# A change to a kernel

A Trainium2 kernel in Tile for eight cores. Each change is traced through the code before it is run; then its result is given, and at the end why.

## The inputs

From the reference program:

~~~python
D_MODEL = 2048
BATCH = 1
SEQ = 128
DEPTH = 2
DEC_BATCH = 1
DEC_SEQ = 256
PAST_LEN = 128
GRID_W = 64
EXPAND = 2
E_MIX = EXPAND * D_MODEL
E_A = E_MIX // 2
E_B = E_MIX - E_A
HEAD_DIM = 128
N_HEADS_A = E_A // HEAD_DIM
NA_ROWS = 8
NA_COLS = 16
NA_QB = 16
NA_KS = NA_QB + NA_COLS
SHORT_CONV = 3
E_C = E_MIX
CONF_CONV = 31
N_EVEN = (DEPTH + 1) // 2
N_ODD = DEPTH // 2
ALPHA = (2.0 * DEPTH) ** 0.25
BETA = (8.0 * DEPTH) ** -0.25
LN_EPS = 1e-5
NEG_BIG = -1e30
kernel_name = "hybrid_natten_shortconv_conformer_dit_step"
_drawn_inputs = setup_float32
def setup_float32(seed: int = 0) -> dict:
    key = jax.random.key(0)
    ks = jax.random.split(key, 24)
    f32 = jnp.float32
    nrm = lambda k, s: jax.random.normal(k, s, f32)
    return {
        "x_prompt": nrm(ks[0], (BATCH, SEQ, D_MODEL)),
        "x_sample": nrm(ks[1], (DEC_BATCH, DEC_SEQ, D_MODEL)),
        "cache_k": nrm(ks[2], (DEC_BATCH, N_EVEN, PAST_LEN, N_HEADS_A, HEAD_DIM)),
        "cache_v": nrm(ks[3], (DEC_BATCH, N_EVEN, PAST_LEN, N_HEADS_A, HEAD_DIM)),
        "c": nrm(ks[4], (DEC_BATCH, D_MODEL)),
        "c_ctx": nrm(ks[5], (D_MODEL,)),
        "w_ada": nrm(ks[6], (DEPTH, D_MODEL, 3 * D_MODEL)) * D_MODEL ** -0.5,
        "b_ada": nrm(ks[7], (DEPTH, 3 * D_MODEL)) * 0.01,
        "ln_g": 1.0 + 0.01 * nrm(ks[8], (DEPTH, D_MODEL)),
        "ln_b": 0.01 * nrm(ks[9], (DEPTH, D_MODEL)),
        "w_in_even": nrm(ks[10], (N_EVEN, D_MODEL, 4 * E_A + 4 * E_B)) * D_MODEL ** -0.5,
        "conv_short_w": nrm(ks[11], (N_EVEN, SHORT_CONV, E_B)) * SHORT_CONV ** -0.5,
        "rpb": 0.02 * nrm(ks[12], (N_EVEN, N_HEADS_A, 2 * NA_ROWS - 1, 2 * NA_COLS - 1)),
        "w_out_even": nrm(ks[13], (N_EVEN, E_MIX, D_MODEL)) * (E_MIX ** -0.5) * BETA,
        "w_in_odd": nrm(ks[14], (N_ODD, D_MODEL, 3 * E_C)) * D_MODEL ** -0.5,
        "conv_conf_w": nrm(ks[15], (N_ODD, CONF_CONV, E_C)) * CONF_CONV ** -0.5,
        "conv_conf_b": 0.01 * nrm(ks[16], (N_ODD, E_C)),
        "ln_conf_g": 1.0 + 0.01 * nrm(ks[17], (N_ODD, E_C)),
        "ln_conf_b": 0.01 * nrm(ks[18], (N_ODD, E_C)),
        "w_out_odd": nrm(ks[19], (N_ODD, E_C, D_MODEL)) * (E_C ** -0.5) * BETA,
    }
def setup_float32(seed=0):
    import zlib
    import numpy as np
    out = dict(_drawn_inputs(seed))
    spreads = {}
    factors = {'cache_k': 4.48,
     'cache_v': 4.059,
     'b_ada': 5.251,
     'ln_g': 12.908,
     'ln_b': 12.911,
     'rpb': 200.0,
     'conv_conf_b': 23.292,
     'ln_conf_g': 200.0,
     'ln_conf_b': 200.0}
    for name, (base, spread) in spreads.items():
        noise = np.random.default_rng([zlib.crc32(name.encode()), seed]).standard_normal(out[name].shape)
        drawn = base * np.exp(spread * noise) if base else spread * noise
        out[name] = __import__('jax').numpy.asarray(drawn.astype(out[name].dtype))
    for name, factor in factors.items():
        out[name] = (out[name] * factor).astype(out[name].dtype)
    return out
def setup_inputs():
    return {k: jnp.asarray(v).astype(jnp.bfloat16) for k, v in setup_float32(0).items()}
~~~

## The kernel

This version passes the check below. Parts that the changes do not touch are left out, as marked.

~~~python
import numpy as np
import concourse.bass as bass
from concourse import mybir
BF = mybir.dt.bfloat16
F32 = mybir.dt.float32
ALU = mybir.AluOpType
ACT = mybir.ActivationFunctionType
AX = mybir.AxisListType
GROUPS = [list(range(8))]
CORES = ("core_a", "core_b", "hbm")
ALPHA = 4.0 ** 0.25
EPS = 1e-5
NEG = -1e30
WARM = 6
def input_shard_spec():
    return {
        "cache_k": (None, None, None, CORES, None),
        "cache_v": (None, None, None, CORES, None),
        "rpb": (None, CORES, None, None),
        "conv_short_w": (None, None, CORES),
        "conv_conf_w": (None, None, CORES),
        "conv_conf_b": (None, CORES),
        "ln_conf_g": (None, CORES),
        "ln_conf_b": (None, CORES),
        "w_out_odd": (None, CORES, None),
    }
def _const_bf():
    ident = np.eye(128, dtype=np.float32)
    sel = np.zeros((128, 2, 32), np.float32)
    for i in range(2):
        for r in range(8):
            for p in range(16):
                sel[r * 16 + p, i, i * 16 + p] = 1.0
    rev = np.zeros((128, 128), np.float32)
    for l in range(2):
        for j in range(64):
            rev[l * 64 + j, l * 64 + 63 - j] = 1.0
    mask = np.zeros((128, 64), np.float32)
    for j in range(64):
        cq = 63 - j
        s = min(max(cq - 8, 0), 48)
        for ck in range(64):
            if not (s <= ck < s + 16):
                mask[j, ck] = NEG
    mask[64:] = mask[:64]
    ones = np.full((128, 1), 1.0 / 4096, np.float32)
    pick = np.zeros((128, 8), np.float32)
    for q in range(4):
        for st in range(2):
            pick[32 * q + st, 2 * q + st] = 1.0
    chan = np.kron(np.eye(32, dtype=np.float32), np.ones((4, 4), np.float32))
    back = np.zeros((128, 4, 32), np.float32)
    for c in range(32):
        for f in range(4):
            back[4 * c + 3 - f, f, c] = 1.0
    return np.concatenate(
        [ident, sel.reshape(128, 64), rev, mask, chan, back.reshape(128, 128), ones, pick], axis=1
    )
def _const_f32():
    avg = np.zeros((128, 128), np.float32)
    for a in range(128):
        for b in range(128):
            if a % 16 == b % 16:
                avg[a, b] = 1.0 / 2048
    return np.concatenate([avg, np.eye(128, dtype=np.float32)], axis=1)
def kernel(tc, ins, outs):
    nc = tc.nc
# ... lines 68 to 71 left out
    with ExitStack() as es:
        wp = es.enter_context(tc.tile_pool(name="w", bufs=6))
        w2 = es.enter_context(tc.tile_pool(name="w2", bufs=4))
        sb = es.enter_context(tc.tile_pool(name="sb", bufs=1))
        tp = es.enter_context(tc.tile_pool(name="tp", bufs=2))
        dr = es.enter_context(tc.tile_pool(name="dr", bufs=1, space=bass.MemoryType.DRAM))
        pm = es.enter_context(tc.tile_pool(name="pm", bufs=4, space=bass.MemoryType.PSUM))
        pa = es.enter_context(tc.tile_pool(name="pa", bufs=2, space=bass.MemoryType.PSUM))
        pt = es.enter_context(tc.tile_pool(name="pt", bufs=2, space=bass.MemoryType.PSUM))
        E_ = mybir.EngineType
        es.enter_context(tc.manual_schedule(engines={E_.PE, E_.SP, E_.Pool, E_.Activation, E_.DVE}))
        def psum_mm():
            return pm.tile([128, 512], F32, name="mm", tag="mm")
        def psum_aux():
            return pa.tile([128, 512], F32, name="aux", tag="aux")
        def psum_tr():
            return pt.tile([128, 1024], BF, name="tr", tag="tr")
        class Group:
            def __init__(self, dsts):
                self.cm = tc.collective(replica_groups=GROUPS, shared_outs=list(dsts), sems=len(dsts))
                self.cc = self.cm.__enter__()
                self.left = len(dsts)
                self.slots = list(zip(dsts, self.cc.sems))
            def reserve(self):
                return self.slots.pop(0)
            def send(self, src, slot=None, repeat=None, rearrange=None, sizes=None):
                dst, r = slot or self.reserve()
                n = self.cc.remote_dma_broadcast_einops(
                    dst, src, remote_sem=r, repeat=repeat, rearrange=rearrange, sizes=sizes
                )
                self.cc.wait_inc(r, n, acquire=[dst])
                self.left -= 1
                if not self.left:
                    self.cm.__exit__(None, None, None)
        grp = {}
        def dap(src, pattern, off=0):
            return bass.AP(src.tensor, src.offset + off, pattern)
        x_in = {"S": ins["x_sample"], "P": ins["x_prompt"]}
        TT = {"S": 256, "P": 128}
        CH = (("S", 0), ("S", 1), ("P", 0))
        crow = sb.tile([32, 128], BF, name="crow")
        nc.scalar.dma_start(out=crow[0:16, :], in_=ins["c"][:, :].rearrange("o (k p) -> (o k) p", p=128))
        nc.scalar.dma_start(out=crow[16:32, :], in_=ins["c_ctx"][:].rearrange("(k p) -> k p", p=128))
        cb = sb.tile([128, 649], BF, name="cb")
# ... lines 116 to 126 left out
        def load_half(t, src2d, start, h):
            nc.sync.dma_start(
                out=t[:, 8 * h : 8 * h + 8, :],
                in_=src2d[h * 1024 : h * 1024 + 1024, bass.ds(start, 256)].rearrange("(k p) c -> p k c", p=128),
            )
        def load_cols(t, src2d, start):
            nc.sync.dma_start(
                out=t[:], in_=src2d[:, bass.ds(start, 256)].rearrange("(k p) c -> p k c", p=128)
            )
        def wtile():
            return wp.tile([128, 16, 256], BF, name="w", tag="w")
        def w2tile():
            t = w2.tile([128, 4608], BF, name="w2", tag="w2")
            return t[:, 0:4096].rearrange("p (k c) -> p k c", k=16)
# ... lines 141 to 146 left out
        brow = sb.tile([12, 128], BF, name="brow")
# ... lines 148 to 150 left out
        for st, mt in (("P", 1), ("S", 2)):
            t = sb.tile([128, mt, 256], BF, name=f"xcol{st}")
            nc.sync.dma_start(out=t[:], in_=x_in[st][0, :, own].rearrange("(m p) c -> p m c", p=128))
            xcol[st] = t
        wseg = {"q": wtile(), "k": wtile()}
        load_cols(wseg["q"], we, pid * 256)
        mhalf = sb.tile([128, 4], F32, name="mhalf")
        nc.gpsimd.memset(mhalf[:], -0.5)
        epsr = sb.tile([128, 2], F32, name="epsr")
        nc.gpsimd.memset(epsr[:, 0:1], 0.0)
        nc.gpsimd.memset(epsr[:, 1:2], EPS)
        crow31 = sb.tile([124, 128], BF, name="crow31")
# ... lines 163 to 165 left out
        bconf = sb.tile([4, 128], BF, name="bconf")
        nc.gpsimd.dma_start(out=bconf[:], in_=ins["conv_conf_b"][0].rearrange("(j c) -> j c", j=4))
        hT = {}
        for st in ("P", "S"):
            hT[st] = sb.tile([128, TT[st] // 128, 8, 256], BF, name=f"hT{st}", tag=f"hT{st}")
        shg = sb.tile([128, 8, 4], F32, name="shg")
        grp["h"] = Group([hT["P"][:, 0], hT["S"][:, 0], hT["S"][:, 1], shg[:]])
        wpad = sb.tile([128, 4, 40], BF, name="wpad")
        nc.gpsimd.memset(wpad[:], 0.0)
        sel4 = sb.tile([128, 4, 4, 32, 4], BF, name="sel4")
# ... lines 176 to 179 left out
        for st in ("S", "P"):
            ups[st] = sb.tile([128, 2, TT[st] + 2], BF, name=f"up{st}")
            for e in (0, TT[st] + 1):
                nc.gpsimd.memset(ups[st][:, :, e : e + 1], 0.0)
        sc = sb.tile([128, 16, 32], BF, name="sc")
# ... lines 185 to 187 left out
        cT = sb.tile([128, 32], F32, name="cT")
        nc.vector.tensor_copy(cT[:], tps[:, 0:32])
        cth = sb.tile([128, 32], F32, name="cth")
        nc.scalar.activation(cth[:], cT[:], ACT.Tanh, scale=0.5)
        cs2 = sb.tile([128, 32], F32, name="cs2")
# ... lines 193 to 200 left out
        def ada_mm(l, q, ps, col, halves=(0, 1), js=(0, 1)):
            w = ada[l, q]
            for j in js:
                for kt in range(16):
                    nc.tensor.matmul(
                        ps[:, col + 2 * j : col + 2 * j + 2],
                        w[:, kt, j * 128 : j * 128 + 128],
                        sc[:, kt, 0:2],
                        start=kt == 0,
                        stop=kt == 15,
                    )
        def ada_out(l, q, ps, col, name, plus=0.0):
            t = sb.tile([128, 2, 2], F32, name=name)
            nc.vector.scalar_tensor_tensor(
                t[:],
                ps[:, col : col + 4].rearrange("p (j s) -> p j s", j=2),
                plus,
                bT[:, :, 3 * l + q : 3 * l + q + 1].broadcast_to([128, 2, 2]),
                ALU.add,
                ALU.add,
            )
            return t
        tps = psum_tr()
        nc.tensor.transpose(tps[:, 0:4], bconf[:], ident[0:4, 0:4])
        pTb = sb.tile([128, 4], BF, name="pTb")
        nc.vector.tensor_copy(pTb[:], tps[:, 0:4])
        nc.tensor.transpose(tps[:, 4:128], crow31[:], ident[0:124, 0:124])
        nc.vector.tensor_scalar(
            wpad[:, :, 4:35], tps[:, 4:128].rearrange("p (t k) -> p t k", t=4), 0.5, None, ALU.mult
        )
        wexp = sb.tile([128, 16, 36], BF, name="wexp")
        bph = sb.tile([128, 16], F32, name="bph")
        def spread4(i, f):
            return sel4[:, i, f].rearrange("p c f -> p (c f)")
        def conv_params(hf):
            ps = psum_aux()
            for n in range(8):
                g = 8 * hf + n
                for f in range(4):
                    nc.tensor.matmul(
                        ps[:, n * 36 : n * 36 + 36],
                        spread4(g % 4, f),
                        wpad[:, g // 4, f : f + 36],
                        start=f == 0,
                        stop=f == 3,
                    )
            if hf:
                for i in range(4):
                    for f in range(4):
                        nc.tensor.matmul(
                            ps[:, 288 + 4 * i : 292 + 4 * i], spread4(i, f), pTb[:], start=f == 0, stop=f == 3
                        )
                nc.vector.tensor_copy(
                    bph[:].rearrange("p (t i) -> p i t", t=4), ps[:, 288:304].rearrange("p (i t) -> p i t", i=4)
                )
            nc.vector.tensor_copy(
                wexp[:, 8 * hf : 8 * hf + 8, :], ps[:, 0:288].rearrange("p (g k) -> p g k", g=8)
            )
        def pe_warm(n):
            ps = psum_mm()
            for _ in range(n):
                nc.tensor.matmul(
                    ps[:], ident, sel4[:, 0].rearrange("p f c g -> p (f c g)"), start=True, stop=True
                )
        conv_params(0)
        xT = {}
        xTt = psum_tr()
        def x_trans(st):
            mt = TT[st] // 128
            xT[st] = xTt[:, 0:256] if st == "P" else xTt[:, 256:768]
            for m in range(mt):
                for j in range(2):
                    nc.tensor.transpose(
                        xT[st][:, (m * 2 + j) * 128 : (m * 2 + j) * 128 + 128],
                        xcol[st][:, m, j * 128 : j * 128 + 128],
                        ident,
                    )
        psA = psum_aux()
        ada_mm(0, 1, psA, 0)
        tps = psum_tr()
        nc.tensor.transpose(tps[:, 0:12], brow[:], ident[0:12, 0:12])
        bT = sb.tile([128, 2, 6], F32, name="bT")
        nc.vector.tensor_copy(bT[:].rearrange("p j q -> p (j q)"), tps[:, 0:12])
        x_trans("P")
        scale0 = ada_out(0, 1, psA, 0, "scale0", 1.0)
        x_trans("S")
        hloc = {}
        for st, ci in (("P", 1), ("S", 0)):
            mt = TT[st] // 128
            loc = sb.tile([128, mt, 2, 128], BF, name=f"hloc{st}")
            hloc[st] = loc
            for j in range(2):
                xv = xT[st][:, 0 : 256 * mt].rearrange("p (m j t) -> p m j t", m=mt, j=2)[:, :, j, :]
                if st == "P":
                    nc.vector.tensor_scalar(loc[:, :, j, :], xv, scale0[:, j, ci : ci + 1], None, ALU.mult)
                else:
                    nc.scalar.activation(loc[:, :, j, :], xv, ACT.Copy, scale=scale0[:, j, ci : ci + 1])
        conv_params(1)
        pe_warm(WARM)
        for st, m in (("P", 0), ("S", 0), ("S", 1)):
            grp["h"].send(hloc[st][:, m].rearrange("p j t -> p (j t)"), repeat="R p f -> S p R f")
        nc.gpsimd.memset(wseg["k"][0:1, 0, 0:1], 0.0)
        prow = sb.tile([14, 128], BF, name="prow")
        nc.gpsimd.dma_start(
            out=prow[0:6, :], in_=ins["conv_short_w"][0].rearrange("k (j c) -> j k c", j=2)
        )
        for n, k in enumerate(("ln_conf_g", "ln_conf_b")):
            nc.gpsimd.dma_start(
                out=prow[6 + 4 * n : 10 + 4 * n, :], in_=ins[k][0].rearrange("(j c) -> j c", j=4)
            )
        load_cols(wseg["k"], we, pid * 256 + 2048)
        ada[0, 0] = w2tile()
        load_cols(ada[0, 0], w_ada[0], pid * 256)
        wseg["v"] = wtile()
        load_cols(wseg["v"], we, pid * 256 + 2 * 2048)
        def load_seg(name, n):
            wseg[name] = wtile()
            load_cols(wseg[name], we, pid * 256 + n * 2048)
        def load_ada(l, q):
            ada[l, q] = w2tile()
            load_cols(ada[l, q], w_ada[l], pid * 256 + q * 2048)
        kc = sb.tile([128, 256], BF, name="kc")
        vc = sb.tile([128, 256], BF, name="vc")
        rpbT = sb.tile([128, 2, 7, 64], BF, name="rpbT")
        cf = sb.tile([128, 256], F32, name="cf")
        avg = cf[:, 0:128]
        xres = sb.tile([128, 3, 256], BF, name="xres")
        gb_t = sb.tile([128, 4, 256], BF, name="gb_t")
        def late_loads():
            load_cols(wseg["ga"], we, pid * 256 + 3 * 2048)
            nc.sync.dma_start(out=cb[:, 128:649], in_=cb_d[:, 128:649])
            nc.sync.dma_start(out=kc[:], in_=ins["cache_k"][0, 0].rearrange("l h d -> l (h d)"))
            nc.sync.dma_start(out=vc[:], in_=ins["cache_v"][0, 0].rearrange("l h d -> l (h d)"))
            rp = ins["rpb"]
            for h in range(2):
                src = rp[0, h]
                for l in range(2):
                    nc.sync.dma_start(
                        out=rpbT[64 * l : 64 * l + 64, h, :, :],
                        in_=bass.AP(
                            src.tensor, h * 465 + (4 - l) * 31 + 15 - 63, [[1, 64], [31, 7], [1, 64]]
                        ),
                    )
            nc.sync.dma_start(out=cf[:], in_=cf_d[:, :])
            load_ada(0, 2)
            load_ada(1, 0)
            load_seg("cg", 5)
            load_ada(1, 1)
            load_ada(1, 2)
            load_seg("xin", 6)
            load_seg("gb", 7)
            load_seg("bg", 4)
            for n, (st, m) in enumerate(CH):
                nc.sync.dma_start(
                    out=xres[:, n, :],
                    in_=x_in[st][0, bass.ds(pid * 16 + m * 128, 16), :].rearrange("p (b c) -> b p c", b=8),
                )
            for n, k in enumerate(("ln_g", "ln_b")):
                for l in range(2):
                    src = ins[k][l, :]
                    nc.sync.dma_start(
                        out=gb_t[:, 2 * n + l, :], in_=dap(src, [[256, 8], [0, 16], [1, 256]])
                    )
        def params():
            tps = psum_tr()
            nc.tensor.transpose(tps[:, 0:14], prow[:], ident[0:14, 0:14])
            pT = sb.tile([128, 14], F32, name="pT")
            nc.vector.tensor_copy(pT[:], tps[:, 0:14])
            pT2 = sb.tile([128, 8], F32, name="pT2")
            nc.vector.tensor_scalar(pT2[:], tps[:, 6:14], 0.5, None, ALU.mult)
            for h in range(2):
                nc.vector.tensor_tensor(
                    rpbT[:, h, :, :],
                    rpbT[:, h, :, :],
                    maskc.unsqueeze(1).broadcast_to([128, 7, 64]),
                    ALU.add,
                )
            tps = psum_tr()
            for h in range(2):
                nc.tensor.transpose(tps[:, h * 128 : h * 128 + 128], kc[:, h * 128 : h * 128 + 128], ident)
            kcT = sb.tile([128, 2, 128], BF, name="kcT")
            nc.vector.tensor_copy(kcT[:].rearrange("p h l -> p (h l)"), tps[:, 0:256])
            pT4 = sb.tile([128, 8], F32, name="pT4")
            nc.vector.tensor_scalar(pT4[:], pT2[:], 0.5, None, ALU.mult)
            return pT, pT2, pT4, kcT
        def h0(st, kt):
            return hT[st][:, :, kt // 2, (kt % 2) * 128 : (kt % 2) * 128 + 128]
        def proj(st, w, hk, mid=None, at=15):
            T = TT[st]
            ps = psum_mm()
            for j in range(2):
                for kt in range(16):
                    nc.tensor.matmul(
                        ps[:, j * T : j * T + T],
                        w[:, kt, j * 128 : j * 128 + 128],
                        hk(st, kt),
                        start=kt == 0,
                        stop=kt == 15,
                    )
                    if isinstance(mid, dict):
                        if j * 16 + kt in mid:
                            mid[j * 16 + kt]()
                    elif j * 16 + kt == at and mid:
                        mid()
            return ps[:, 0 : 2 * T].rearrange("p (j t) -> p j t", j=2)
        def act(st, name, dt=BF, shape=None, tag=None):
            T = TT[st]
            return sb.tile(shape or [128, 2, T], dt, name=f"{name}{st}", tag=f"{tag or name}{st}")
        E = {"S": {}, "P": {}}
        def raw(st, name, mid=None, at=15):
            if st == "P" or mid:
                E[st][name] = proj(st, wseg[name], h0, mid, at)
                return
            ps = psum_mm()
            for m in range(2):
                for j in range(2):
                    for kt in range(16):
                        nc.tensor.matmul(
                            ps[:, j * 256 + m * 128 : j * 256 + m * 128 + 128],
                            wseg[name][:, kt, j * 128 : j * 128 + 128],
                            hT[st][:, m, kt // 2, (kt % 2) * 128 : (kt % 2) * 128 + 128],
                            start=kt == 0,
# ... lines 423 to 425 left out
        def shift_send():
            psA = psum_aux()
            ada_mm(0, 0, psA, 0)
            shift0 = ada_out(0, 0, psA, 0, "shift0")
            grp["h"].send(shift0[:].rearrange("p j s -> p (j s)"), repeat="R p f -> S p R f")
            wseg["ga"] = wtile()
            nc.gpsimd.memset(wseg["ga"][0:1, 0, 0:1], 0.0)
        def shift_apply():
            sh = shg[:].rearrange("p r (j s) -> p (r j) s", j=2)
            shb = sb.tile([128, 16, 2], BF, name="shb")
            nc.vector.tensor_copy(shb[:], sh)
            for st, n, split in (("P", 1, 10), ("S", 0, 11)):
                for kt in range(16):
                    h = h0(st, kt)
                    if kt < split:
                        nc.vector.tensor_scalar(h, h, sh[:, kt, n : n + 1], None, ALU.add)
                    else:
                        nc.scalar.activation(h, h, ACT.Identity, bias=sh[:, kt, n : n + 1])
            ps = psum_aux()
            for n, name in enumerate(("q", "k")):
                for j in range(2):
                    for kt in range(16):
                        nc.tensor.matmul(
                            ps[:, 4 * n + 2 * j : 4 * n + 2 * j + 2],
                            wseg[name][:, kt, j * 128 : j * 128 + 128],
                            shb[:, kt, :],
                            start=kt == 0,
                            stop=kt == 15,
                        )
            bias = sb.tile([128, 2, 2, 2], F32, name="qkb")
            nc.vector.tensor_scalar(
                bias[:, 0].rearrange("p j s -> p (j s)"), ps[:, 0:4], 128.0**-0.5, None, ALU.mult
            )
            nc.vector.tensor_copy(bias[:, 1].rearrange("p j s -> p (j s)"), ps[:, 4:8])
            for st, n in (("P", 1), ("S", 0)):
                q = act(st, "q")
                k = act(st, "k")
                for j in range(2):
                    nc.scalar.activation(
                        q[:, j, :], E[st]["q"][:, j, :], ACT.Identity, bias=bias[:, 0, j, n : n + 1], scale=128.0**-0.5
                    )
                    nc.vector.tensor_scalar(
                        k[:, j, :], E[st]["k"][:, j, :], bias[:, 1, j, n : n + 1], None, ALU.add
                    )
                E[st]["q"] = q
                E[st]["k"] = k
        def do_v(st):
            mt = TT[st] // 128
            ps = pt.tile([128, 512], F32, name="trf", tag="tr") if st == "S" else psum_aux()
            for m in range(mt):
                for kt in range(16):
                    nc.tensor.matmul(
                        ps[:, m * 256 : m * 256 + 256],
                        hT[st][:, m, kt // 2, (kt % 2) * 128 : (kt % 2) * 128 + 128],
                        wseg["v"][:, kt, :],
                        start=kt == 0,
                        stop=kt == 15,
                    )
            E[st]["v"] = act(st, "v", shape=[128, mt, 256])
            nc.scalar.activation(
                E[st]["v"][:].rearrange("p m c -> p (m c)"), ps[:, 0 : mt * 256], ACT.Copy
            )
        def do_ga(st):
            ps = proj(st, wseg["ga"], h0)
            th = act(st, "th", F32)
            nc.scalar.activation(th[:], ps, ACT.Tanh, scale=0.5)
            E[st]["ga"] = act(st, "ga")
            nc.vector.scalar_tensor_tensor(E[st]["ga"][:], th[:], 1.0, ps, ALU.add, ALU.mult)
            E[st]["o"] = act(st, "o", shape=[128, 4, TT[st]])
        def do_cg(st):
            ps = proj(st, wseg["cg"], h0)
            E[st]["cg"] = act(st, "cg")
            nc.scalar.activation(E[st]["cg"][:], ps, ACT.Copy)
        def do_xin(st, mid=None):
            T = TT[st]
            ps = proj(st, wseg["xin"], h0, mid)
            up = ups[st]
            nc.vector.tensor_tensor(up[:, :, 1 : T + 1], ps, E[st]["cg"][:], ALU.mult)
        def do_cv(st):
            T = TT[st]
            up = ups[st]
            cv = act(st, "cv", F32)
            for j in range(2):
                nc.vector.tensor_scalar(
                    cv[:, j, :], up[:, j, 0:T], pT[:, 3 * j : 3 * j + 1], None, ALU.mult
                )
                for k in (1, 2):
                    nc.vector.scalar_tensor_tensor(
                        cv[:, j, :],
                        up[:, j, k : k + T],
                        pT[:, 3 * j + k : 3 * j + k + 1],
                        cv[:, j, :],
                        ALU.mult,
                        ALU.add,
                    )
            E[st]["cv"] = cv
        def do_gb(st, mid=None, at=15):
            E[st]["gbp"] = proj(st, wseg["gb"], h0, mid, at)
        def do_gbe(st):
            ps = E[st]["gbp"]
            cv = E[st]["cv"]
            th = act(st, "th", F32)
            nc.scalar.activation(th[:], ps, ACT.Tanh, scale=0.5)
            sg = act(st, "sg", F32)
            nc.vector.scalar_tensor_tensor(sg[:], th[:], 1.0, ps, ALU.add, ALU.mult)
            nc.vector.scalar_tensor_tensor(cv[:], sg[:], 0.5, cv[:], ALU.mult, ALU.mult)
        def do_bg(st):
            ps = proj(st, wseg["bg"], h0)
            nc.vector.tensor_tensor(E[st]["o"][:, 2:4, :], ps, E[st]["cv"][:], ALU.mult)
        A = {}
        def att_scores(st, h):
            nk = 3 if st == "S" else 1
            K = nk * 128
            e = E[st]
            for m in range(TT[st] // 128):
                ps = psum_aux()
                qm = e["q"][:, h, m * 128 : m * 128 + 128]
                if st == "S":
                    nc.tensor.matmul(
                        ps[:, 0:256],
                        rev,
                        rpbT[:, h, 3 - 2 * m : 7 - 2 * m, :].rearrange("p a b -> p (a b)"),
                        start=True,
                        stop=False,
                    )
                    nc.tensor.matmul(ps[:, 0:256], qm, e["k"][:, h, :], start=False, stop=True)
                    nc.tensor.matmul(ps[:, 256:384], qm, kcT[:, h, :], start=True, stop=True)
                else:
                    nc.tensor.matmul(ps[:, 0:128], qm, e["k"][:, h, :], start=True, stop=True)
                mx = tp.tile([128, 1], F32, name="mx")
                nc.vector.tensor_reduce(mx[:], ps[:, 0:K], axis=AX.X, op=ALU.max, negate=True)
                pe = tp.tile([128, 384], BF, name="pe")
                sm = tp.tile([128, 1], F32, name="sm")
                nc.scalar.activation(pe[:, 0:K], ps[:, 0:K], ACT.Exp, bias=mx[:], accum_out=sm[:])
                A[st, h, m] = pe, sm
        def att_probs(st, h):
            K = 384 if st == "S" else 128
            for m in range(TT[st] // 128):
                pe, sm = A[st, h, m]
                rc = tp.tile([128, 1], F32, name="rc")
                nc.vector.reciprocal(rc[:], sm[:])
                pn = tp.tile([128, 384], BF, name="pn")
                nc.vector.tensor_scalar(pn[:, 0:K], pe[:, 0:K], rc[:], None, ALU.mult)
                A[st, h, m] = pn
        def att_trans(st, h):
            nk = 3 if st == "S" else 1
            K = nk * 128
            pT_ = act(st, f"pT{h}", shape=[128, nk, TT[st]])
            A[st, h] = pT_
            for m in range(TT[st] // 128):
                tps = psum_tr()
                for b in range(nk):
                    nc.tensor.transpose(
                        tps[:, b * 128 : b * 128 + 128], A[st, h, m][:, b * 128 : b * 128 + 128], ident
                    )
                nc.vector.tensor_copy(
                    pT_[:, :, m * 128 : m * 128 + 128],
                    tps[:, 0:K].rearrange("p (b q) -> p b q", b=nk),
                )
        def att_pv(st, h):
            T = TT[st]
            nk = 3 if st == "S" else 1
            e = E[st]
            po = psum_aux()
            for b in range(nk):
                if b < T // 128:
                    vv = e["v"][:, b, h * 128 : h * 128 + 128]
                else:
                    vv = vc[:, h * 128 : h * 128 + 128]
                nc.tensor.matmul(po[:, 0:T], vv, A[st, h][:, b, :], start=b == 0, stop=b == nk - 1)
            nc.vector.scalar_tensor_tensor(
                e["o"][:, h, :], po[:, 0:T], 0.5, e["ga"][:, h, :], ALU.mult, ALU.mult
            )
        def wo_view(tiles):
            v = [t[:].rearrange("p a b -> p (a b)").rearrange("p (k c) -> p k c", k=2) for t in tiles]
            return lambda kt, jc: v[kt // 2][:, kt % 2, jc * 512 : jc * 512 + 512]
        def out_proj(o, tok, wo, group, mid=None, evac=(0, 1, 0, 1)):
            part = tp.tile([128, 2048], BF, name="part")
            slot = group.reserve()
            for jc in range(4):
                ps = psum_mm()
                out_mm(ps[:], o, tok, wo, jc, range(4))
                out_evac(part[:, jc * 512 : jc * 512 + 512], ps[:], evac[jc])
                if jc == 1 and mid:
                    mid()
            group.send(part[:], slot, rearrange="R (S p) f -> S (R p) f")
            return slot[0]
        def out_mm(dst, o, tok, wo, jc, kts, cols=slice(0, 512)):
            for kt in kts:
                nc.tensor.matmul(
                    dst, o[:, kt, tok : tok + 128], wo(kt, jc)[:, cols], start=kt == 0, stop=kt == 3
                )
        def out_evac(dst, ps, eng):
            if eng:
                nc.scalar.activation(dst, ps, ACT.Copy)
            else:
                nc.vector.tensor_copy(dst, ps)
        def out_late(o, tok, wo, group, mid=None, mid2=None):
            part = tp.tile([128, 2048], BF, name="part")
            slot = group.reserve()
            ps = [psum_mm() for _ in range(4)]
            for jc in range(4):
                out_mm(ps[jc][:], o, tok, wo, jc, (0, 1))
            if mid:
                mid()
            for jc in range(4):
                out_mm(ps[jc][:], o, tok, wo, jc, (2, 3))
                out_evac(part[:, jc * 512 : jc * 512 + 512], ps[jc][:], jc % 2)
                if jc == 2 and mid2:
                    mid2()
            group.send(part[:], slot, rearrange="R (S p) f -> S (R p) f")
            return slot[0]
        def out_last(o, tok, wo, group):
            part = tp.tile([128, 2048], BF, name="part")
# ... lines 640 to 652 left out
        def ln_sum(recv, gate, res):
            ps = psum_aux()
            for jc in range(4):
                for i in range(2):
                    nc.tensor.matmul(
                        ps[32 * jc : 32 * jc + 32, 0:256],
                        sel[:, i, :],
                        recv[:, jc * 512 + i * 256 : jc * 512 + i * 256 + 256],
                        start=i == 0,
                        stop=i == 1,
                        tile_position=(0, 32 * jc),
                    )
            z = tp.tile([128, 256], F32, name="z")
            s = tp.tile([128, 2], F32, name="s")
            nc.vector.tensor_tensor(z[:], ps[:, 0:256], gate, ALU.mult)
            nc.vector.scalar_tensor_tensor(
                z[:], res, ALPHA, z[:], ALU.mult, ALU.add, accum_out=s[:, 0:1]
            )
            zq = tp.tile([128, 256], F32, name="zq")
            nc.scalar.activation(zq[:], z[:], ACT.Square, accum_out=s[:, 1:2])
            return z, s
        def ln_stat(z, s):
            pst = psum_aux()
            nc.tensor.matmul(pst[:, 0:2], avg, s[:], start=True, stop=True)
            t = tp.tile([128, 4], F32, name="t")
            nc.vector.tensor_tensor(t[:, 0:2], pst[:, 0:2], epsr[:], ALU.add)
            nc.vector.scalar_tensor_tensor(
                t[:, 2:3], t[:, 0:1], t[:, 0:1], t[:, 1:2], ALU.mult, ALU.subtract, reverse1=True
            )
            nc.gpsimd.tensor_tensor(t[:, 3:4], t[:, 2:3], mhalf[:, 0:1], ALU.pow)
            return t
        def ln_apply(out, z, t, g, b):
            tmp = tp.tile([128, 256], F32, name="tmp")
            nc.vector.scalar_tensor_tensor(tmp[:], z[:], t[:, 0:1], g, ALU.subtract, ALU.mult)
            nc.vector.scalar_tensor_tensor(out, tmp[:], t[:, 3:4], b, ALU.mult, ALU.add)
        vec = {}
        REST = ((0, 2), (1, 0), (1, 1), (1, 2))
        def ada_rest():
            ps = psum_mm()
            for kt in range(16):
                for n, lq in enumerate(REST):
                    nc.tensor.matmul(
                        ps[32 * n : 32 * n + 32, 0:256],
                        sc[:, kt, :],
                        ada[lq][:, kt, :],
                        start=kt == 0,
                        stop=kt == 15,
                        tile_position=(0, 32 * n),
                    )
                for j in range(2 if kt == 0 else 0):
                    for n, (l, q) in enumerate(REST):
                        r = 6 * j + 3 * l + q
                        nc.tensor.matmul(
                            ps[32 * n : 32 * n + 32, j * 128 : j * 128 + 128],
                            ident[0:12, r : r + 1].broadcast_to([12, 32]),
                            brow[:],
                            start=False,
                            stop=False,
                            tile_position=(0, 32 * n),
                        )
            vr = sb.tile([128, 256], BF, name="vr")
            nc.vector.tensor_copy(vr[:], ps[:, 0:256])
            return vr
        def vec_gather(vr):
            ps = psum_aux()
            nc.tensor.matmul(ps[0:8, 0:256], pick, vr[:], start=True, stop=True)
            vrow = sb.tile([8, 256], BF, name="vrow")
            nc.vector.tensor_copy(vrow[:], ps[0:8, 0:256])
            vd = dr.tile([8, 8, 256], BF, name="vd")
            grp["v"] = Group([vd[:], kvf[:]])
            grp["v"].send(vrow[:], repeat="R r c -> S R r c")
            grp["v"].send(kv[:].rearrange("p a b -> p (a b)"), repeat="R p f -> S p R f")
            vt = sb.tile([128, 4, 2, 256], BF, name="vt")
            for n, st in enumerate(("S", "P")):
                for q, name in enumerate(("gate0", "B", "A", "gate1")):
                    vec[name, st] = vt[:, q, n, :]
            return vt, vd[0, 0]
        def vec_affine(st):
            tmp = tp.tile([128, 256], F32, name="tmp")
            nc.vector.scalar_tensor_tensor(tmp[:], vec["A", st], 1.0, gb_t[:, 2, :], ALU.add, ALU.mult)
            nc.vector.tensor_tensor(vec["B", st], tmp[:], vec["B", st], ALU.add)
            nc.vector.scalar_tensor_tensor(vec["A", st], vec["A", st], 1.0, gb_t[:, 0, :], ALU.add, ALU.mult)
        y1 = sb.tile([128, 3, 256], F32, name="y1")
        hT1 = {}
        hbs = {}
        def b_mod(n, z, t):
            st, m = CH[n]
            hbs[n] = tp.tile([128, 256], BF, name="hb")
            ln_apply(hbs[n][:], z, t, vec["A", st], vec["B", st])
        def b_send(n):
            st, m = CH[n]
            hb = hbs[n]
            tps = psum_tr()
            for i in range(2):
                nc.tensor.transpose(
                    tps[:, i * 128 : i * 128 + 128], hb[:, i * 128 : i * 128 + 128], ident
                )
            loc = tp.tile([128, 256], BF, name="hl1")
            nc.scalar.activation(loc[:], tps[:, 0:256], ACT.Copy)
            grp["b" + st].send(loc[:], repeat="R p f -> S p R f")
        def b_keep(n, z, t):
            ln_apply(y1[:, n, :], z, t, gb_t[:, 0, :], gb_t[:, 2, :])
        def h1(st, kt):
            b, hf = kt // 2, kt % 2
            lo = hf * 128 + b * 16
            return hT1[st][:, :, :, lo : lo + 16]
        wct = {}
        cw_left = [(ct, i) for ct in range(4) for i in range(4)]
        def cw(n, eng=nc.vector):
            for _ in range(min(n, len(cw_left))):
                conv_weights(*cw_left.pop(0), eng)
        def conv_weights(ct, i, eng):
            if i == 0:
                t = w2.tile([128, 4608], BF, name="w2", tag="w2")
                wct[ct] = t[:].rearrange("p (i d c g) -> p i d c g", i=4, d=9, c=32)
            eng.tensor_tensor(
                wct[ct][:, i],
                wexp[:, 4 * ct + i, :].rearrange("p (d g) -> p d g", d=9).unsqueeze(2).broadcast_to([128, 9, 32, 4]),
                chan.unsqueeze(1).broadcast_to([128, 9, 32, 4]),
                ALU.mult,
            )
        uph = sb.tile([128, 16, 120], BF, name="uph")
        nc.gpsimd.memset(uph[:], 0.0)
        raw("P", "q")
        raw("S", "q")
        raw("P", "k")
        raw("S", "k", shift_send, 9)
        late_loads()
        shift_apply()
        do_v("P")
        do_v("S")
        pT, pT2, pT4, kcT = params()
        kv = sb.tile([128, 2, 256], BF, name="kv")
        kvf = sb.tile([128, 8, 512], BF, name="kvf", tag="g8")
        do_ga("P")
        tps = psum_tr()
        for h in range(2):
            nc.tensor.transpose(tps[:, h * 128 : h * 128 + 128], E["P"]["k"][:, h, :], ident)
        nc.vector.tensor_copy(kv[:, 0, :], tps[:, 0:256])
        nc.vector.tensor_copy(kv[:, 1, :], E["P"]["v"][:, 0, :])
        do_ga("S")
        att_scores("S", 0)
        att_probs("S", 0)
        do_cg("S")
        att_trans("S", 0)
        att_scores("S", 1)
        att_probs("S", 1)
        vr = ada_rest()
        cw(4)
        do_xin("S")
        att_pv("S", 0)
        att_trans("S", 1)
        do_cv("S")
        do_gb("S", {7: lambda: att_scores("P", 0), 23: lambda: att_scores("P", 1)})
        att_pv("S", 1)
        for h in range(2):
            att_probs("P", h)
        vt, src = vec_gather(vr)
        do_gbe("S")
        cw(1)
        do_bg("S")
        for h in range(2):
            att_trans("P", h)
        wo_e = []
        for half in range(2):
            t = wtile()
            nc.sync.dma_start(
                out=t[:].rearrange("p a b -> p (a b)").rearrange("p (k c) -> p k c", k=2),
                in_=ins["w_out_even"][0, bass.ds(pid * 256 + half * 2048, 256), :].rearrange(
                    "(k p) c -> p k c", p=128
                ),
            )
            wo_e.append(t)
        wo_even = wo_view(wo_e)
        nc.sync.dma_start(
            out=vt[:].rearrange("p q s c -> p (q s c)"), in_=dap(src, [[2048, 8], [0, 16], [1, 2048]])
        )
        for n in range(2):
            nc.sync.dma_start(
                out=outs[2 + n][0, 0].rearrange("t (R h) d -> t R (h d)", R=8),
                in_=kvf[:, :, n * 256 : n * 256 + 256],
            )
        rcv = [sb.tile([128, 2048], BF, name=f"rcv{n}") for n in range(3)]
        hT1["S"] = sb.tile([128, 2, 8, 256], BF, name="h1S", tag="hTS")
        ga = Group([rcv[0][:], rcv[1][:], hT1["S"][:, 0], hT1["S"][:, 1], rcv[2][:]])
        grp["bS"] = ga
        r0 = out_late(E["S"]["o"], 0, wo_even, ga)
        for h in range(2):
            att_pv("P", h)
        cw(1)
        r1 = out_proj(E["S"]["o"], 128, wo_even, ga)
        vec_affine("S")
        zs0 = ln_sum(r0, vec["gate0", "S"], xres[:, 0, :])
        do_cg("P")
        t0 = ln_stat(*zs0)
        b_mod(0, zs0[0], t0)
        zs1 = ln_sum(r1, vec["gate0", "S"], xres[:, 1, :])
        do_xin("P", lambda: b_send(0))
        t1 = ln_stat(*zs1)
        b_mod(1, zs1[0], t1)
        do_gb("P", lambda: b_send(1), 31)
        do_cv("P")
        do_gbe("P")
        do_bg("P")
        r2 = out_late(E["P"]["o"], 0, wo_even, ga)
        vec_affine("P")
        b_keep(0, zs0[0], t0)
        b_keep(1, zs1[0], t1)
        cw(1)
        wod = ins["w_in_odd"][0]
        wod_t = {}
        for key, off in (("a0", 0), ("b0", 4096), ("a1", 256), ("b1", 4352), ("g0", 8192), ("g1", 8448)):
            wod_t[key] = wtile()
            if key == "b1":
                nc.gpsimd.memset(wod_t[key][0:1, 0, 0:1], 0.0)
            for half in range(2):
                load_half(wod_t[key], wod, pid * 512 + off, half)
        wo_o = []
        for half in range(2):
            t = wtile()
            nc.sync.dma_start(
                out=t[:].rearrange("p a b -> p (a b)").rearrange("p (k c) -> p k c", k=2),
                in_=ins["w_out_odd"][0, half * 256 : half * 256 + 256, :].rearrange(
                    "(k p) c -> p k c", p=128
                ),
            )
            wo_o.append(t)
        wo_odd = wo_view(wo_o)
        u = sb.tile([128, 4, 384], BF, name="u")
        uv = sb.tile([128, 16, 96], BF, name="uv", tag="oS")
        uc = sb.tile([128, 4, 384], BF, name="uc", tag="pT1S")
        sq = sb.tile([128, 4, 384], BF, name="sq", tag="sgS")
        g = sb.tile([128, 4, 384], BF, name="g", tag="cvS")
        o = sb.tile([128, 4, 384], BF, name="od", tag="g8")
        OFF = {"S": 0, "P": 256}
        def odd_a(st, half, mid=None, at=15):
            return proj(st, wod_t[f"a{half}"], h1, mid, at)
        def odd_b(st, half, psa, mid=None):
            psb = proj(st, wod_t[f"b{half}"], h1, mid)
            th = act(st, "th", F32)
            nc.scalar.activation(th[:], psb, ACT.Tanh, scale=0.5)
            nc.vector.scalar_tensor_tensor(
                u[:, 2 * half : 2 * half + 2, OFF[st] : OFF[st] + TT[st]], th[:], 1.0, psa, ALU.add, ALU.mult
            )
        def odd_g(st, half):
            odd_g_ev(st, half, odd_g_mm(st, half))
        def odd_g_mm(st, half, mid=None, at=15):
            return proj(st, wod_t[f"g{half}"], h1, mid, at)
        def odd_g_ev(st, half, ps):
            th = act(st, "th", F32)
            nc.scalar.activation(th[:], ps, ACT.Tanh, scale=0.5)
            nc.vector.scalar_tensor_tensor(
                g[:, 2 * half : 2 * half + 2, OFF[st] : OFF[st] + TT[st]], th[:], 1.0, ps, ALU.add, ALU.mult
            )
        def odd_g_one(st, half, j):
            ps = psum_mm()
            for kt in range(16):
                nc.tensor.matmul(
                    ps[:, 0 : TT[st]],
                    wod_t[f"g{half}"][:, kt, j * 128 : j * 128 + 128],
                    h1(st, kt),
                    start=kt == 0,
                    stop=kt == 15,
                )
            return ps[:, 0 : TT[st]]
        def odd_g_tanh(st, j, ps):
            th = sb.tile([128, TT[st]], F32, name=f"thh{j}{st}", tag="thS" if j == 0 else f"thh{j}{st}")
            nc.scalar.activation(th[:], ps, ACT.Tanh, scale=0.5)
            return th
        def odd_g_mul(st, ct, th, ps):
            nc.vector.scalar_tensor_tensor(
                g[:, ct, OFF[st] : OFF[st] + TT[st]], th[:], 1.0, ps, ALU.add, ALU.mult
            )
        def to_phase(half):
            banks = [psum_aux(), psum_aux()]
            banks += [pt.tile([128, 512], F32, name="trf", tag="tr") for _ in range(2)]
# ... lines 929 to 984 left out
        def stats_send():
            pst = psum_aux()
            for m in range(3):
                for n, src in enumerate((uc, sq)):
                    for ct in range(4):
                        nc.tensor.matmul(
                            pst[:, 2 * m + n : 2 * m + n + 1],
                            src[:, ct, m * 128 : m * 128 + 128],
                            avg_bf,
                            start=ct == 0,
                            stop=ct == 3,
                        )
            sl = sb.tile([128, 6], F32, name="sl")
            nc.vector.tensor_copy(sl[:], pst[:, 0:6])
            grp["bP"].send(sl[:], repeat="R p f -> S p R f")
        def stats():
            tot = sb.tile([128, 3, 2], F32, name="tot")
# ... lines 1002 to 1004 left out
            va = sb.tile([128, 3, 2], F32, name="vas")
# ... lines 1006 to 1009 left out
            mr = sb.tile([128, 2, 3], BF, name="mr")
# ... lines 1011 to 1013 left out
        def spread(mr):
            ms = []
            for n in range(2):
# ... lines 1017 to 1025 left out
                t = sb.tile([128, 384], BF, name=f"ms{n}")
# ... lines 1027 to 1032 left out
        th2 = sb.tile([128, 4, 384], BF, name="th2", tag="pT0S")
        def odd_norm(st, mean, rs):
# ... lines 1035 to 1039 left out
            for ct in range(4):
                nc.scalar.activation(
                    th2[:, ct, s], uc[:, ct, s], ACT.Tanh, bias=pT2[:, 4 + ct : 5 + ct], scale=pT2[:, ct : ct + 1]
                )
                nc.vector.tensor_scalar(
                    sq[:, ct, s], uc[:, ct, s], pT4[:, ct : ct + 1], pT4[:, 4 + ct : 5 + ct], ALU.mult, ALU.add
                )
        def odd_gate(st, half=None):
            s = slice(OFF[st], OFF[st] + TT[st])
            c = slice(0, 4) if half is None else slice(2 * half, 2 * half + 2) if half < 2 else slice(half, half + 1)
            nc.vector.tensor_tensor(g[:, c, s], sq[:, c, s], g[:, c, s], ALU.mult)
            nc.vector.scalar_tensor_tensor(o[:, c, s], th2[:, c, s], 1.0, g[:, c, s], ALU.add, ALU.mult)
        def final(n, z, t, group, pieces=1):
            st, m = CH[n]
            yo = tp.tile([128, 256], BF, name="hb")
# ... lines 1055 to 1057 left out
            for e in range(pieces):
                k = 128 // pieces
                group.send(yo[k * e : k * e + k, :], repeat="R (b p) f -> S (R p) b f", sizes={"p": 16})
                stores.append(
                    lambda e=e, w=2048 // pieces, b=8 // pieces: nc.sync.dma_start(
                        out=dst[0, m * 128 : m * 128 + 128, w * e : w * e + w],
                        in_=fin[st][:, m, b * e : b * e + b].rearrange("p b f -> p (b f)"),
# ... lines 1065 to 1067 left out
        hT1["P"] = sb.tile([128, 1, 8, 256], BF, name="h1P", tag="hTP")
        sr = sb.tile([128, 8, 6], F32, name="sr")
        grp["bP"] = Group([hT1["P"][:, 0], sr[:]])
        pa_ = odd_a("S", 0)
        zs2 = ln_sum(r2, vec["gate0", "P"], xres[:, 2, :])
        cw(1)
        odd_b("S", 0, pa_, lambda: None)
        t2 = ln_stat(*zs2)
        b_mod(2, zs2[0], t2)
        pa_ = odd_a("S", 1, lambda: b_send(2), 23)
        b_keep(2, zs2[0], t2)
        cw(4)
        odd_b("S", 1, pa_)
        cw(2)
        pa_ = odd_a("P", 0)
        cw(1)
        odd_b("P", 0, pa_)
        cw(1)
        pa_ = odd_a("P", 1)
        to_phase(0)
# ... lines 1088 to 1095 left out
        from_phase(2)
        pm_ = odd_g_mm("P", 0, {7: lambda: from_phase(3), 23: stats_send})
        odd_g_ev("P", 0, pm_)
        pm_ = odd_g_mm("P", 1)
# ... lines 1100 to 1117 left out
        ms = []
        pm_ = odd_g_mm("S", 0, lambda: ms.extend(spread(tot)), 7)
        mean, rs = ms
        odd_norm("P", mean, rs)
# ... lines 1122 to 1136 left out
        r0 = out_late(
# ... lines 1138 to 1140 left out
            go,
            lambda: zs2.extend(ln_sum(r2, vec["gate1", "P"], y1[:, 2, :])),
            lambda: t2.append(ln_stat(*zs2)),
        )
        final(2, zs2[0], t2[0], go)[0]()
# ... lines 1146 to 1153 left out
        tc.add_manual_dep(
# ... lines 1155 to 1162 left out
~~~

## The check

Each version is built for the chip and then run in the instruction-level simulator with its race detector on. The run must end, and the outputs must be finite and agree with the reference within bounds. A version can fail by a data race, a semaphore race, a deadlock, NaN or inf, wrong values, a read of memory that it has not written, or a refusal by the build. The simulator fills memory that was never written with NaN and refuses most reads of bytes that still belong to an earlier tile. Tile gives a tile its slot at its first write; tiles of one tag take their slots in the order in which the code first writes them, while other ready work may be reordered; a deadlock over slots is found when the kernel is built.

## Change 1, to the kernel above

~~~diff
--- before.py
+++ after.py
@@ -11,7 +11,7 @@
 ALPHA = 4.0 ** 0.25
 EPS = 1e-5
 NEG = -1e30
-WARM = 6
+WARM = 1
 def input_shard_spec():
     return {
         "cache_k": (None, None, None, CORES, None),
@@ -262,7 +262,6 @@
                 nc.tensor.matmul(
                     ps[:], ident, sel4[:, 0].rearrange("p f c g -> p (f c g)"), start=True, stop=True
                 )
-        conv_params(0)
         xT = {}
         xTt = psum_tr()
         def x_trans(st):
@@ -295,6 +294,7 @@
                     nc.vector.tensor_scalar(loc[:, :, j, :], xv, scale0[:, j, ci : ci + 1], None, ALU.mult)
                 else:
                     nc.scalar.activation(loc[:, :, j, :], xv, ACT.Copy, scale=scale0[:, j, ci : ci + 1])
+        conv_params(0)
         conv_params(1)
         pe_warm(WARM)
         for st, m in (("P", 0), ("S", 0), ("S", 1)):
@@ -342,13 +342,13 @@
                         ),
                     )
             nc.sync.dma_start(out=cf[:], in_=cf_d[:, :])
+            load_seg("cg", 5)
+            load_seg("xin", 6)
             load_ada(0, 2)
             load_ada(1, 0)
-            load_seg("cg", 5)
+            load_seg("gb", 7)
             load_ada(1, 1)
             load_ada(1, 2)
-            load_seg("xin", 6)
-            load_seg("gb", 7)
             load_seg("bg", 4)
             for n, (st, m) in enumerate(CH):
                 nc.sync.dma_start(
@@ -529,8 +529,8 @@
             sg = act(st, "sg", F32)
             nc.vector.scalar_tensor_tensor(sg[:], th[:], 1.0, ps, ALU.add, ALU.mult)
             nc.vector.scalar_tensor_tensor(cv[:], sg[:], 0.5, cv[:], ALU.mult, ALU.mult)
-        def do_bg(st):
-            ps = proj(st, wseg["bg"], h0)
+        def do_bg(st, mid=None, at=15):
+            ps = proj(st, wseg["bg"], h0, mid, at)
             nc.vector.tensor_tensor(E[st]["o"][:, 2:4, :], ps, E[st]["cv"][:], ALU.mult)
         A = {}
         def att_scores(st, h):
@@ -781,10 +781,10 @@
         shift_apply()
         do_v("P")
         do_v("S")
-        pT, pT2, pT4, kcT = params()
         kv = sb.tile([128, 2, 256], BF, name="kv")
         kvf = sb.tile([128, 8, 512], BF, name="kvf", tag="g8")
         do_ga("P")
+        pT, pT2, pT4, kcT = params()
         tps = psum_tr()
         for h in range(2):
             nc.tensor.transpose(tps[:, h * 128 : h * 128 + 128], E["P"]["k"][:, h, :], ident)
@@ -797,20 +797,20 @@
         att_trans("S", 0)
         att_scores("S", 1)
         att_probs("S", 1)
-        vr = ada_rest()
-        cw(4)
         do_xin("S")
         att_pv("S", 0)
         att_trans("S", 1)
         do_cv("S")
         do_gb("S", {7: lambda: att_scores("P", 0), 23: lambda: att_scores("P", 1)})
         att_pv("S", 1)
+        vr = ada_rest()
         for h in range(2):
             att_probs("P", h)
-        vt, src = vec_gather(vr)
         do_gbe("S")
-        cw(1)
-        do_bg("S")
+        cw(3)
+        vg = []
+        do_bg("S", lambda: vg.extend(vec_gather(vr)), 7)
+        vt, src = vg
         for h in range(2):
             att_trans("P", h)
         wo_e = []
@@ -839,7 +839,7 @@
         r0 = out_late(E["S"]["o"], 0, wo_even, ga)
         for h in range(2):
             att_pv("P", h)
-        cw(1)
+        cw(3)
         r1 = out_proj(E["S"]["o"], 128, wo_even, ga)
         vec_affine("S")
         zs0 = ln_sum(r0, vec["gate0", "S"], xres[:, 0, :])
~~~

### Trace

1. Hunks in order.
- `WARM = 6` becomes 1: fewer matmuls into one `mm` tile.
- `conv_params(0)` moves from before `xTt` to just before `conv_params(1)`: `aux` rotation, `wexp[:, 0:8]`.
- `late_loads`: the SP order becomes cg, xin, ada(0,2), ada(1,0), gb, ada(1,1), ada(1,2), bg; tags `w` (6) and `w2` (4).
- `do_bg` gains `mid` and `at`.
- `params()` moves after `do_ga("P")`: `tr` tiles, `rpbT`, `pT*`, `kcT`.
- `ada_rest()` moves from before `do_xin("S")` to after `att_pv("S", 1)`: `mm` rotation, `vr`.
- `cw(4)` and `cw(1)` become one `cw(3)`; `vec_gather` runs inside `do_bg("S")` at index 7.
- The `cw(1)` after `att_pv("P", h)` becomes `cw(3)`.

2. `pe_warm(1)`. It takes one `mm` tile whatever n is, and one matmul with `start=True, stop=True` writes all 512 columns. Nothing reads that tile, and the rotation of `mm` does not shift.

3. `conv_params(0)` moved. The `aux` order was cp0, psA, cp1 and is now psA, cp0, cp1. With two slots, cp1 takes psA's bank. Could it overwrite psA before it is read? `scale0 = ada_out(0, 1, psA, 0, ...)` comes earlier in the code, and the tile release puts that DVE read ahead of cp1's first matmul. cp0 takes the other bank. For `hf=0` the matmuls write columns 0:288 and the copy reads exactly 0:288. `wexp` is first read by `cw`, long after both copies, and `bph` is written under `hf=1` as before. `wpad[:, :, 4:35]` is written before either call. Lines 176 to 179 (part of `sel4`) are left out, but they stand ahead of both the old and new places.

4. Tag `w`. First writes run q, k, v, ga (memset in `shift_send`), cg, xin, which fills six slots. gb takes q's slot and bg takes k's, the same order as before. The gb load now blocks the SP queue earlier, ahead of ada(1,1). Does PE need anything queued behind it before q is released? q's last reads are the bias matmuls in `shift_apply`, which need `wseg["q"]`, `wseg["k"]` and `shb`. The two weight loads are ahead of gb on SP, and `shb` comes from `shg`, which the Pool sends fill. There is no cycle.

5. Tag `w2`. The order is ada(0,1), (0,0), (0,2), (1,0), (1,1), (1,2), unchanged. (1,1) takes (0,1)'s slot, last read by `ada_mm(0, 1, ...)`; (1,2) takes (0,0)'s, last read in `shift_send`. Both reads precede `late_loads`. `ada_rest` now reads its four tiles later, and the loads are still ahead of it.

6. Conv weights. `wct[0]` is the seventh `w2` tile and takes (0,2)'s slot; `wct[1]` takes (1,0)'s. A `cw` ahead of `ada_rest` would make DVE wait on a release that PE could reach only through later DVE work. The first `cw(3)` follows `vr = ada_rest()`, so those PE reads need nothing from it. Counts before: 4+1+1+1+1+4+2+1+1 = 16. After: 3+3+1+1+4+2+1+1 = 16. Trip by trip, the first `cw(3)` does ct 0, i 0..2; the second does (0,3), (1,0), (1,1), reaching 6 as the old code did there. From that point the pop sequence is identical.

7. `params()` after `do_ga("P")`. Are any of its results read in between? `do_ga` uses `wseg["ga"]`, `hT`, `th` and an `mm` tile only. The `tr` order is still `trf` from `do_v("S")`, two `params` tiles, then the kv transposes. First readers: `rpbT` and `kcT` in `att_scores("S", 0)`, `pT` in `do_cv("S")`, all later. On SP the loads of `kc` and `rpbT` stay ahead of the gb load that waits.

8. `ada_rest` and the `mm` banks. Relative slots: cg 0, xin 1, gb 2, ada 3, bg 0. gbp(S) is held until `do_gbe("S")`, which comes after `ada_rest`; bank 2 is not reused until `out_late`. bg in bank 0 waits for the ACT copy of cg, issued long before. `out_late` then takes all four banks, whose readers (xin multiply, `do_gbe`, `vr` copy, bg multiply) all precede it. Inside `ada_rest` each quadrant's start matmul covers columns 0:256 and the brow matmuls add with `start=False`, so the accumulation is unchanged.

9. `do_bg("S", lambda: vg.extend(vec_gather(vr)), 7)`. `proj` sees a non-dict, and `elif j * 16 + kt == at and mid` fires once, at j=0, kt=7. `vec_gather` returns the pair `vt, vd[0, 0]`, so `vt, src = vg` unpacks two items. Does the pick matmul spoil the open bg group? The Trainium skill's PSUM page limits the clearing by a first matmul to the bank it writes; pick writes an `aux` bank while bg is in `mm`. bg's other 24 matmuls continue unharmed.

10. A wait cycle around the callback? PE's pick needs `vr`, whose copy is on DVE ahead of `att_probs("P")`, `do_gbe` and `cw(3)`. `aux` order is pv S0, scores P0, scores P1, pv S1, gather; gather needs scores P1 released by its reduce and Exp, both issued inside `do_gb`. The `vrow` copy follows `cw(3)` on DVE and waits only on pick; the bg multiply comes after it. `do_gbe` needs gbp, finished on PE before `ada_rest`. All edges point backward.

11. Group "v". `Group([vd[:], kvf[:]])` opens after group "h" spent its fourth slot in `shift_send`, and closes with its second send inside the callback, before `ga` opens. `kv` was fully written after `do_ga("P")`. `kvf` is the first tile of tag `g8`. The SP load of `vt` from `src` and the stores from `kvf` come later, behind the `acquire=[dst]` waits.

12. `ga`'s destination `hT1["S"]` reuses tag `hTS`. The last reader is `do_bg("S")`, whose matmuls are all issued before the new tile, callback included.

13. `pn`, `pe`, `sm` (two slots): `att_probs("P")` keeps its place relative to `att_trans("S", 1)`, which reads the older `pn` tiles first. SBUF growth is nil. The bodies behind the manual dependency at the end are partly left out and not decisive here.

14. Weighing: no fault followed from any place. The riskiest new access is `vec_gather` within the open bg accumulation, closed by `ps = psum_aux()` giving another bank and by `vr`'s copy being earlier on DVE. Next is `wct[0]` over ada(0,2), closed by `cw(3)` standing after `vr = ada_rest()`. The forecast is a pass.

Verdict before the run: it passes the check (chance of passing: 90 in 100).

### Result

The version passed the check.

## Why change 1 passed

A near version read memory that it had not written, or went out of bounds:

~~~text
concourse.bass_interp.WorkerFailure: Worker process crashed during simulation: 1 (exit code 1), 2 (exit code 1), 3 (exit code 1), 4 (exit code 1), 5 (exit code 1), 6 (exit code 1), 7 (exit code 1), 8 (exit code 1)
Worker 1 raised RuntimeError: Attempt to read data for sbuf tensor w2_1748 (id: 179) accessed memory that's potentially conflicting with
- w2_574 (line 139, id: 55)
(The other workers' errors are in this exception's `raised`, and on stderr.)
~~~

From that version to this one:

~~~diff
--- before.py
+++ after.py
@@ -808,5 +808,5 @@
             att_probs("P", h)
         do_gbe("S")
-        cw(2)
+        cw(3)
         vg = []
         do_bg("S", lambda: vg.extend(vec_gather(vr)), 7)
~~~

The place with no slack is the list `cw_left`, which holds 4 × 4 = 16 pairs `(ct, i)`. Each printed `cw(n)` pops n of them, and no printed line finishes a remainder. This version pops 3+3 and then 1+1+4+2+1+1, exactly 16, as the kernel before it did with 4+1+1+1+1+4+2+1+1. The line that keeps it right is `cw(3)` before `vg = []`.

The near version has `cw(2)` there and pops 15. The last pair, (3, 3), is never popped, so `wct[3][:, 3]` (columns 3456:4608 of a 4608-column `w2` tile) is never written under its new tile. The message fits: a read of `w2_1748`, likely `wct[3]`, met bytes still belonging to `w2_574`, an older tile allocated in `w2tile()`. By rotation over four slots that is likely the weight tile of (1, 2). The reading lines are left out, probably in the conv phases. The deciding rule comes from the code's count and from the checker's refusal to read an earlier tile's bytes.

The new `vec_gather` callback is safe: its pick matmul writes an `aux` bank, while the open `bg` group accumulates in an `mm` bank.

On a chip. No chip run of this version is shown, and a pass in the simulator leaves that open.

The trace in hindsight. Step 6 decided it: it counted both sums as 16 and followed the pops to (1, 1), which recounts correctly. It did not say that one fewer leaves (3, 3) unwritten, nor did step 14 rank this risk. One sentence in step 6 is too wide: "A `cw` ahead of `ada_rest` would make DVE wait on a release that PE could reach only through later DVE work". That holds at the old place before `do_xin("S")`; directly before the moved `ada_rest()`, every DVE result that PE needs was issued earlier. Step 7 says that `do_ga` uses a list of tiles "only", which leaves out the `ga` tile that it writes; no `params()` result depends on that tile, so its conclusion stands. The pass settles the doubts on the callback and the slot rotation for the checker. Step 13 left the manual dependency open as unprinted, and the run passed with it.

To carry over. When calls that each do a share of a fixed work list are moved or merged, add the shares again and compare the sum with the list's length; one short leaves part of a reused slot holding the old tile.
